# Finer slot tiers for the expert passes, and early attention-side output projection of the first token tiles on different PSUM banks

A Trainium2 kernel in raw Bass, reviewed for correctness before it was run.

## The reference

~~~python
import math
import jax, jax.numpy as jnp
from jax import lax
import numpy as np
D_MODEL = 1024
BATCH = 1
SEQ = 1024
DEPTH = 1
CHUNK = 64
D_MIX = D_MODEL
D_CONV = D_MIX // 2
CONV_GROUPS = 8
CONV_WIDTH = 31
HEAD_DIM = 64
N_HEADS = (D_MIX - D_CONV) // HEAD_DIM
N_KV = 2
GROUP = N_HEADS // N_KV
WINDOW = 128
WINDOW_CHUNKS = WINDOW // CHUNK
IN_COLS = 2 * D_CONV + N_HEADS * HEAD_DIM + 2 * N_KV * HEAD_DIM
N_EXPERTS = 32
TOP_K = 4
D_FF = D_MODEL
SWIGLU_LIMIT = 7.0
SWIGLU_ALPHA = 1.702
EXPERT_BLOCK = 128
EPS = 1e-5
kernel_name = "hybrid_conformer_swa_sink_moe_block"
def rms_norm(x, g):
    xf = x.astype(jnp.float32)
    y = xf * lax.rsqrt(jnp.mean(xf * xf, axis=-1, keepdims=True) + EPS)
    return (y * g.astype(jnp.float32)).astype(x.dtype)
def layer_norm(x, g, b):
    xf = x.astype(jnp.float32)
    mu = jnp.mean(xf, axis=-1, keepdims=True)
    var = jnp.mean(jnp.square(xf - mu), axis=-1, keepdims=True)
    y = (xf - mu) * lax.rsqrt(var + EPS)
    return (y * g.astype(jnp.float32) + b.astype(jnp.float32)).astype(x.dtype)
def conformer_conv_group(a, conv_w, conv_b, ln_g, ln_b):
    val, gate = a[..., :D_CONV], a[..., D_CONV:]
    z = val * jax.nn.sigmoid(gate)
    z = lax.conv_general_dilated(
        z, conv_w[:, None, :].astype(z.dtype), window_strides=(1,),
        padding=[(CONV_WIDTH - 1, 0)],
        dimension_numbers=("NWC", "WIO", "NWC"),
        feature_group_count=D_CONV) + conv_b
    z = layer_norm(z, ln_g, ln_b)
    return jax.nn.silu(z)
def swa_sink_attention(q, k, v, q_norm_g, k_norm_g, sinks):
    B, S, _ = q.shape
    NC = S // CHUNK
    q = rms_norm(q.reshape(B, S, N_HEADS, HEAD_DIM), q_norm_g)
    k = rms_norm(k.reshape(B, S, N_KV, HEAD_DIM), k_norm_g)
    q = q.reshape(B, NC, CHUNK, N_KV, GROUP, HEAD_DIM)
    k = k.reshape(B, NC, CHUNK, N_KV, HEAD_DIM)
    v = v.reshape(B, NC, CHUNK, N_KV, HEAD_DIM)
    def band(t):
        parts = []
        for j in range(WINDOW_CHUNKS - 1, -1, -1):
            shifted = jnp.concatenate([jnp.zeros_like(t[:, :j]), t[:, :NC - j]], axis=1) if j > 0 else t
            parts.append(shifted)
        return jnp.concatenate(parts, axis=2)
    kb, vb = band(k), band(v)
    scale = 1.0 / math.sqrt(HEAD_DIM)
    s = jnp.einsum("bnqhgd,bnkhd->bnhgqk", q, kb,
                   preferred_element_type=jnp.float32) * scale
    chunk_id = jnp.arange(NC)[:, None]
    key_chunk_offset = (WINDOW_CHUNKS - 1) - jnp.arange(WINDOW)[None, :] // CHUNK
    valid = chunk_id >= key_chunk_offset
    s = jnp.where(valid[None, :, None, None, None, :], s, jnp.finfo(jnp.float32).min)
    sink = sinks.astype(jnp.float32).reshape(N_KV, GROUP)[None, None, :, :, None, None]
    m = jnp.maximum(jnp.max(s, axis=-1, keepdims=True), sink)
    e = jnp.exp(s - m)
    p = e / (jnp.sum(e, axis=-1, keepdims=True) + jnp.exp(sink - m))
    o = jnp.einsum("bnhgqk,bnkhd->bnqhgd", p.astype(vb.dtype), vb)
    return o.reshape(B, S, N_HEADS * HEAD_DIM)
def clamped_swiglu_expert(xb, w1, b1, w2, b2):
    h = xb @ w1 + b1
    x_glu = jnp.minimum(h[..., :D_FF], SWIGLU_LIMIT)
    x_lin = jnp.clip(h[..., D_FF:], -SWIGLU_LIMIT, SWIGLU_LIMIT)
    act = x_glu * jax.nn.sigmoid(SWIGLU_ALPHA * x_glu) * (x_lin + 1.0)
    return act @ w2 + b2
def moe(xf, router_w, router_b, w1, b1, w2, b2):
    T, D = xf.shape
    logits = (xf @ router_w).astype(jnp.float32) + router_b.astype(jnp.float32)
    top_val, top_idx = lax.top_k(logits, TOP_K)
    gates = jax.nn.softmax(top_val, axis=-1)
    A = T * TOP_K
    e_flat = top_idx.reshape(A)
    order = jnp.argsort(e_flat, stable=True)
    e_sorted = e_flat[order]
    counts = jnp.bincount(e_flat, length=N_EXPERTS)
    start = jnp.cumsum(counts) - counts
    padded = (counts + EXPERT_BLOCK - 1) // EXPERT_BLOCK * EXPERT_BLOCK
    pad_end = jnp.cumsum(padded)
    pad_start = pad_end - padded
    dest_sorted = pad_start[e_sorted] + (jnp.arange(A) - start[e_sorted])
    n_blocks = -(-A // EXPERT_BLOCK) + N_EXPERTS
    P = n_blocks * EXPERT_BLOCK
    slot_token = jnp.zeros((P,), jnp.int32).at[dest_sorted].set((order // TOP_K).astype(jnp.int32))
    block_expert = jnp.minimum(
        jnp.searchsorted(pad_end, jnp.arange(n_blocks) * EXPERT_BLOCK, side="right"),
        N_EXPERTS - 1)
    def run_block(args):
        tok, e = args
        return clamped_swiglu_expert(xf[tok], w1[e], b1[e], w2[e], b2[e])
    ys = lax.map(run_block, (slot_token.reshape(n_blocks, EXPERT_BLOCK), block_expert))
    ys = ys.reshape(P, D)
    dest = jnp.zeros((A,), jnp.int32).at[order].set(dest_sorted.astype(jnp.int32))
    y_assign = ys[dest].reshape(T, TOP_K, D)
    return jnp.einsum("tk,tkd->td", gates.astype(y_assign.dtype), y_assign)
def setup_inputs(seed: int = 0) -> dict:
    key = jax.random.key(seed)
    ks = jax.random.split(key, 20)
    f32 = jnp.float32
    nrm = lambda k, shape, s: jax.random.normal(k, shape, f32) * s
    return {
        "x": nrm(ks[0], (BATCH, SEQ, D_MODEL), 1.0),
        "norm1_g": 1.0 + nrm(ks[1], (D_MODEL,), 0.02),
        "w_in": nrm(ks[2], (D_MODEL, IN_COLS), D_MODEL ** -0.5),
        "conv_w": nrm(ks[3], (CONV_WIDTH, D_CONV), CONV_WIDTH ** -0.5),
        "conv_b": nrm(ks[4], (D_CONV,), 0.02),
        "conv_ln_g": 1.0 + nrm(ks[5], (D_CONV,), 0.02),
        "conv_ln_b": nrm(ks[6], (D_CONV,), 0.02),
        "q_norm_g": 1.0 + nrm(ks[7], (HEAD_DIM,), 0.02),
        "k_norm_g": 1.0 + nrm(ks[8], (HEAD_DIM,), 0.02),
        "sinks": nrm(ks[9], (N_HEADS,), 1.0),
        "w_out": nrm(ks[10], (D_MIX, D_MODEL), D_MIX ** -0.5),
        "norm2_g": 1.0 + nrm(ks[11], (D_MODEL,), 0.02),
        "router_w": nrm(ks[12], (D_MODEL, N_EXPERTS), D_MODEL ** -0.5),
        "router_b": nrm(ks[13], (N_EXPERTS,), 0.01),
        "w1": nrm(ks[14], (N_EXPERTS, D_MODEL, 2 * D_FF), D_MODEL ** -0.5),
        "b1": nrm(ks[15], (N_EXPERTS, 2 * D_FF), 0.02),
        "w2": nrm(ks[16], (N_EXPERTS, D_FF, D_MODEL), D_FF ** -0.5),
        "b2": nrm(ks[17], (N_EXPERTS, D_MODEL), 0.02),
    }
def reference(x, norm1_g, w_in, conv_w, conv_b, conv_ln_g, conv_ln_b, q_norm_g,
              k_norm_g, sinks, w_out, norm2_g, router_w, router_b, w1, b1, w2, b2):
    B, S, D = x.shape
    h = x
    for _ in range(DEPTH):
        u = rms_norm(h, norm1_g)
        proj = u @ w_in
        c0 = 2 * D_CONV
        c1 = c0 + N_HEADS * HEAD_DIM
        c2 = c1 + N_KV * HEAD_DIM
        conv_out = conformer_conv_group(proj[..., :c0], conv_w, conv_b, conv_ln_g, conv_ln_b)
        attn_out = swa_sink_attention(proj[..., c0:c1], proj[..., c1:c2], proj[..., c2:],
                                      q_norm_g, k_norm_g, sinks)
        mixed = jnp.concatenate([conv_out, attn_out], axis=-1)
        h = h + mixed @ w_out
        v = rms_norm(h, norm2_g).reshape(B * S, D)
        h = h + moe(v, router_w, router_b, w1, b1, w2, b2).reshape(B, S, D)
    return h
_drawn_inputs = setup_inputs
def setup_inputs(seed=0):
    import zlib
    import numpy as np
    out = dict(_drawn_inputs(seed))
    spreads = {}
    factors = {'q_norm_g': 6.055, 'k_norm_g': 3.577, 'sinks': 4.121, 'b1': 5.498, 'b2': 6.289}
    for name, (base, spread) in spreads.items():
        noise = np.random.default_rng([zlib.crc32(name.encode()), seed]).standard_normal(out[name].shape)
        drawn = base * np.exp(spread * noise) if base else spread * noise
        out[name] = __import__('jax').numpy.asarray(drawn.astype(out[name].dtype))
    for name, factor in factors.items():
        out[name] = (out[name] * factor).astype(out[name].dtype)
    return out
~~~

## The kernel before

This version passed the check below.

Parts that the change does not touch are left out, as marked.

~~~python
from contextlib import ExitStack
import numpy as np
import concourse.bass as bass
from concourse import mybir
P = 128
SEQ, D = 1024, 1024
NT = SEQ // P
KD = D // P
D_CONV, WIDTH = 512, 31
CT = D_CONV // P
PAD = WIDTH - 1
HD, NH, NKV = 64, 8, 2
GROUP = NH // NKV
QKV = NH * HD + 2 * NKV * HD
CHUNK = 64
WIN = 3 * CHUNK
NE, TOPK, FF = 32, 4, 1024
MT = FF // P
SLOTS = 256
TIERS = [96, 104, 112, 120, 128, 136, 144, 152, 160, 168, 176, 192, 216, 256]
QMAX = NE + SEQ * TOPK // SLOTS
ROW = D + NE
LIMIT, ALPHA, EPS = 7.0, 1.702, 1e-5
NEG = -1.0e30
HALF = 512
def hybrid_block(nc, x, norm1_g, w_in, conv_w, conv_b, conv_ln_g, conv_ln_b, q_norm_g, k_norm_g, sinks,
                 w_out, norm2_g, router_w, router_b, w1, b1, w2, b2, out):
    f32, bf16, i32, u32 = mybir.dt.float32, mybir.dt.bfloat16, mybir.dt.int32, mybir.dt.uint32
    ALU, ACT, AX = mybir.AluOpType, mybir.ActivationFunctionType, mybir.AxisListType
    ds = bass.ds
    x2 = x.rearrange("b s d -> (b s) d")
    out2 = out.rearrange("b s d -> (b s) d")
    rows_d = nc.dram_tensor("token_rows", [SEQ, ROW], f32, kind="Internal").ap()
    with ExitStack() as ctx:
        ctx.enter_context(nc.allow_non_contiguous_dma(reason="small constants"))
        def sb(name, shape, dt=f32):
            return ctx.enter_context(nc.sbuf_tensor(name, shape, dt))
        def sem(name):
            return ctx.enter_context(nc.semaphore(name))
        KW = 256
        arena = sb("arena", [P, 184 * KW + 192])
        def part(kib, *shape):
            at = int(kib * KW)
            n = int(np.prod(shape))
            flat = arena[:, at:at + n]
            if len(shape) == 1:
                return flat
            if len(shape) == 2:
                return flat.rearrange("p (a b) -> p a b", a=shape[0])
            return flat.rearrange("p (a b c) -> p a b c", a=shape[0], b=shape[1])
        w1_sb = part(0, KD, 2 * FF)
        w2_sb = part(64, MT, D)
        xT = part(96, KD, SLOTS)
        act = part(104, MT, SLOTS)
        yT = part(112, KD, SLOTS)
        g1 = part(120, 2, SLOTS)
# ... lines 57 to 67 left out
        S = part(9.5, NH, WIN)
# ... lines 69 to 77 left out
        w_cv = part(64, KD, 2 * D_CONV)
        w_o = part(64, KD, D)
        uT = part(96, KD, SEQ)
        hb = part(96, 4, D)
        vrow = part(112, 2, ROW)
        zT = part(128, CT, PAD + SEQ)
# ... lines 84 to 88 left out
        hsq = part(121, D)
        cT = part(144.5, CT, SEQ)
        aT = part(160.5, CT, SEQ)
        xin = part(144.5, NT, D)
        kT = part(176.5, CHUNK + SEQ)
# ... lines 94 to 131 left out
        GT = sb("GT", [NE, P])
# ... lines 133 to 141 left out
        tc = sb("tc", [P, 8])
        limits = sb("limits", [P, len(TIERS) - 1])
        diag = sb("diag", [P, 3, 64])
        tabI = sb("tabI", [P, 144], i32)
# ... lines 146 to 154 left out
        def col(c):
            return cols[:, c:c + 1]
        bank = [ctx.enter_context(nc.psum_tensor(f"bank{b}", [P, HALF], f32)) for b in range(8)]
        x_in = [sem(f"x_in{t}") for t in range(NT)]
        wcv_in, wqkv_in, wo_in = sem("wcv_in"), sem("wqkv_in"), sem("wo_in")
        tap_ready, tap_added = sem("tap_ready"), sem("tap_added")
        rows_in, small_in = sem("rows_in"), sem("small_in")
# ... lines 162 to 166 left out
        glu_mm, glu_ev, z_ready = sem("glu_mm"), sem("glu_ev"), sem("z_ready")
        q_mm, kv_mm, q_ev, kv_ev = sem("q_mm"), sem("kv_mm"), sem("q_ev"), sem("kv_ev")
        hss, hrs, qn_ready = sem("hss"), sem("hrs"), sem("qn_ready")
        qt_mm, qt_ev, s_mm, s_ev = sem("qt_mm"), sem("qt_ev"), sem("s_mm"), sem("s_ev")
        m_ready, e_ready, p_ready = sem("m_ready"), sem("e_ready"), sem("p_ready")
        pt_mm, pt_ev, o_mm, o_ev = sem("pt_mm"), sem("pt_ev"), sem("o_mm"), sem("o_ev")
        conv_done, mean_mm, cen_done, csq_done, var_mm = (sem(n) for n in (
            "conv_done", "mean_mm", "cen_done", "csq_done", "var_mm"))
        lvar, lrs, cn_done, sil_act, mix_ready = (sem(n) for n in (
            "lvar", "lrs", "cn_done", "sil_act", "mix_ready"))
        wo_mm, h_ready, h_sq, h_rs, v_ready = (sem(n) for n in ("wo_mm", "h_ready", "h_sq", "h_rs", "v_ready"))
        vt_mm, vt_ev, lg_mm, lg_neg, eg_ready, gate_ready, mask_ready = (sem(n) for n in (
            "vt_mm", "vt_ev", "lg_mm", "lg_neg", "eg_ready", "gate_ready", "mask_ready"))
# ... lines 180 to 193 left out
        FIRST_TAPS = [(1 + 5 * max(i - 2, 0), 1 + 5 * max(i - 1, 0)) for i in range(2 * CT)]
        assert FIRST_TAPS[-1][1] == WIDTH
        N_ROWS, N_SMALL = 10, 4
        ATTN = range(NT)
        block = ctx.enter_context(nc.Block())
        def store_rows(sp, t):
            sp.wait_ge(gate_ready, t + 1)
            sp.dma_start(rows_d[t * P:(t + 1) * P, :], vrow[:, t % 2, :]).then_inc(row_out[t % 2], 16)
            sp.wait_ge(h2_ready, t + 1)
            sp.dma_start(out2[t * P:(t + 1) * P, :], hb[:, t % 4, :]).then_inc(h_out[t % 4], 16)
        def expert(w, e):
            return w[e] if isinstance(e, int) else w[ds(e, 1), :, :].rearrange("e a b -> (e a) b")
        def load_w1(sp, c, e):
            src = expert(w1, e)
            for side in range(2):
                lo = side * FF + c * 256
                sp.dma_start(w1_sb[:, :, lo:lo + 256],
                             src[:, lo:lo + 256].rearrange("(k p) n -> p k n", p=P)).then_inc(w1_in[c], 16)
        def load_w2(sp, c, e):
            src = expert(w2, e)
            sp.dma_start(w2_sb[:, :, c * HALF:(c + 1) * HALF],
                         src[:, c * HALF:(c + 1) * HALF].rearrange("(k p) n -> p k n", p=P)).then_inc(w2_in[c], 16)
        @block.sync
        def _(sp):
# ... lines 218 to 223 left out
                             ).then_inc(wcv_in, 16)
            sp.dma_start(w_qkv, w_in[:, 2 * D_CONV:].rearrange("(k p) n -> p k n", p=P)).then_inc(wqkv_in, 16)
            sp.wait_ge(glu_mm, 2 * CT)
            sp.dma_start(w_o[:, 0:CT, :], w_out[0:D_CONV, :].rearrange("(k p) n -> p k n", p=P)).then_inc(wo_in, 16)
            for g in range(NKV):
                lo = D_CONV + g * GROUP * HD
                sp.dma_start(w_o[g * HD:(g + 1) * HD, CT:KD, :],
                             w_out[lo:lo + GROUP * HD, :].rearrange("(j p) n -> p j n", p=HD)).then_inc(wo_in, 16)
            sp.wait_ge(pt_ev, 3 * NT)
            sp.wait_ge(o_mm, NT)
            sp.wait_ge(z_ready, 2 * CT)
            for c in range(4):
                load_w1(sp, c, 0)
            sp.wait_ge(var_mm, 2)
            sp.dma_start(b2_sb, b2).then_inc(b2_in, 16)
            for t in range(NT):
                if t >= 2:
                    sp.wait_ge(h_ready, t - 1)
                sp.dma_start(xh[:, t % 2, :], x2[t * P:(t + 1) * P, :]).then_inc(xh_in[t % 2], 16)
                if t >= 2:
                    store_rows(sp, t - 2)
            for t in range(NT - 2, NT):
                store_rows(sp, t)
            sp.wait_ge(wo_mm, 2 * NT)
            for c in range(2):
                load_w2(sp, c, 0)
            sp.wait_ge(tab_ready, 1)
            n_pass = sp.value_load(tabI[0:1, 128:129], min_val=NE, max_val=QMAX)
            with sp.Fori(1, n_pass) as q:
                e = sp.value_load(tabI[0:1, ds(q, 1)], min_val=0, max_val=NE - 1)
                for c in range(4):
                    sp.wait_ge(hid_mm, q * MT + (2 * c + 2 - MT))
                    load_w1(sp, c, e)
                for c in range(2):
                    sp.wait_ge(y_mm, q * KD + (4 * c + 4 - KD))
                    load_w2(sp, c, e)
        def by_tier(eng, tier, body, lo=0, hi=len(TIERS)):
            if hi - lo == 1:
                body(TIERS[lo])
                return
            mid = (lo + hi) // 2
            with eng.If(tier < mid):
                by_tier(eng, tier, body, lo, mid)
            with eng.Else():
                by_tier(eng, tier, body, mid, hi)
        def gather(pool, n):
            pool.wait_ge(idx_ready, n)
            pool.sem_inc(pool_past, 1)
            for h in range(2):
                pool.indirect_dma_start(out=gath[:, h, :], out_offset=None, in_=rows_d,
                                        in_offset=bass.IndirectOffsetOnAxis(ap=idx_next[:, h:h + 1], axis=0)
                                        ).then_inc(gath_in, 16)
        def add_rows(pool, h, n, rows=None):
            pool.indirect_dma_start(out=out2, out_offset=bass.IndirectOffsetOnAxis(ap=idx_cur[0:n, h:h + 1], axis=0),
                                    in_=ytok[0:n, h, :] if rows is None else rows, in_offset=None, compute_op=ALU.add).then_inc(added[h], 16)
        def add_pass(pool, n):
            add_rows(pool, 0, min(n, P))
            if n > P:
                add_rows(pool, 1, n - P)
            else:
                add_rows(pool, 1, 2, zeros)
        @block.gpsimd
        def _(pool):
            own = [0]
            def link(ins):
                own[0] += 1
                ins.then_inc(pool_own, 1)
                pool.wait_ge(pool_own, own[0])
            def rsqrt_mean(dst, src, n, done):
                w = src.shape[-1]
                link(pool.tensor_scalar(src, src, 1.0 / n, EPS, ALU.mult, ALU.add))
                pool.tensor_tensor(dst, src, mhalf[:, 0:w], ALU.pow).then_inc(done, 1)
            link(pool.memset(ident[:], 0.0))
            link(pool.affine_select(out=ident[:], in_=ident[:], compare_op=ALU.not_equal, fill=1.0, base=0,
# ... lines 298 to 318 left out
            for dst, pattern, cm in ((iota_s[:], [[1, SLOTS]], 0), (iota_e[:], [[1, NE]], 0),
                                     (tokcode[:, :, 0], [[1, NT]], 0), (tokcode[:, :, 1], [[0, NT]], 1),
                                     (tokid[:], [[P, NT]], 1), (qcol[:], [[0, 1]], 1)):
                link(pool.iota(dst, pattern=pattern, base=0, channel_multiplier=cm,
                               allow_small_or_imprecise_dtypes=True))
            for i, n in enumerate(TIERS[:-1]):
                pool.memset(limits[:, i:i + 1], float(n))
            link(pool.iota(first_rows[:], pattern=[[2, 2]], base=0, channel_multiplier=1))
# ... lines 327 to 332 left out
            for i in range(2 * CT):
                glu(i)
                for j in range(*FIRST_TAPS[i]):
                    pool.wait_ge(tap_ready, j + 1)
                    if j >= 2:
                        pool.wait_ge(tap_added, j - 1)
                    pool.tensor_tensor(cT[:, 0, :], cT[:, 0, :], tapped[j % 2], ALU.add).then_inc(tap_added, 1)
            for s in range(NT):
                pool.wait_ge(hss, s + 1)
# ... lines 342 to 402 left out
        def _(a):
# ... lines 404 to 408 left out
            def rows(v, n):
                return v.rearrange("(r c) -> r c", r=n)
            as_rows = [(rows30[0:8, :], rows(norm1_g, 8)), (rows30[8:16, :], rows(norm2_g, 8)),
                       (rows30[16:20, :], rows(conv_b, 4)), (rows30[20:24, :], rows(conv_ln_g, 4)),
# ... lines 413 to 416 left out
            small = [(rows_b1, b1.rearrange("e (m c) -> (e m) c", c=P).rearrange("(g r) c -> r g c", r=P)),
                     (rw[:], router_w.rearrange("(k p) e -> p k e", p=P)),
                     (sink[:], rows(sinks, 1).to_broadcast([P, NH])),
                     (rb[:], rows(router_b, 1).to_broadcast([P, NE]))]
            assert len(as_rows) == N_ROWS and len(small) == N_SMALL
            for dst, src in as_rows:
                a.dma_start(dst, src).then_inc(rows_in, 16)
            for t in range(NT):
                a.wait_ge(x_in[t], 16)
                if t >= 1:
                    a.wait_ge(xss, t)
                a.activation(sqx, xin[:, t, :], ACT.Square, accum_out=ss[:, 0, t:t + 1]).then_inc(xss, 1)
            for dst, src in small:
                a.dma_start(dst, src).then_inc(small_in, 16)
            a.wait_ge(cols_done, 1)
            for g in range(0, 2 * KD, 2):
# ... lines 433 to 436 left out
            for i in range(2 * CT):
# ... lines 438 to 442 left out
                for j in range(*FIRST_TAPS[i]):
                    z = zT[:, 0, j:j + SEQ]
                    if j == 1:
                        a.wait_ge(z_ready, 2)
                        a.activation(cT[:, 0, :], zT[:, 0, 0:SEQ], ACT.Identity, scale=col(CW), bias=col(CB)
                                     ).then_inc(tap_ready, 1)
                    if j >= 3:
                        a.wait_ge(tap_added, j - 2)
                    a.activation(tapped[j % 2], z, ACT.Copy, scale=col(CW + j)).then_inc(tap_ready, 1)
            def take_q(s):
                a.wait_ge(q_mm, s + 1)
                a.activation(qs[:, 0:HALF], bank[4][:], ACT.Copy)
                a.activation(sq[:, 0:HALF], bank[4][:], ACT.Square).then_inc(q_ev, 1)
            def take_kv(s):
                a.wait_ge(kv_mm, s + 1)
# ... lines 458 to 460 left out
                a.activation(sq[:, HALF:HALF + P], bank[5][:, 0:P], ACT.Square)
                a.activation(vv[:, s, :], bank[5][:, P:2 * P], ACT.Copy).then_inc(kv_ev, 1)
            def take_qT(s):
                a.wait_ge(qt_mm, s + 1)
# ... lines 465 to 472 left out
            def take_PT(s):
                for g in range(NKV):
                    a.wait_ge(pt_mm, 3 * s + g + 1)
                    a.activation(PTc[:, g * GROUP:(g + 1) * GROUP, :],
                                 bank[g][:].rearrange("p (j q) -> p j q", j=GROUP), ACT.Copy).then_inc(pt_ev, 1)
                a.wait_ge(pt_mm, 3 * s + 3)
                a.activation(PTp, bank[2][:].rearrange("p (j q) -> p j q", j=NH), ACT.Copy).then_inc(pt_ev, 1)
            def take_o(s):
                a.wait_ge(o_mm, s + 1)
                a.activation(aT[:, :, s * P:(s + 1) * P], bank[3][:].rearrange("p (j q) -> p j q", j=GROUP), ACT.Copy
                             ).then_inc(o_ev, 1)
            take_kv(0)
            take_q(0)
# ... lines 486 to 498 left out
            for i in range(2 * CT):
                h, c = divmod(i, CT)
                a.wait_ge(cen_done, i + 1)
                a.activation(sqT[:, c, h * HALF:(h + 1) * HALF], cT[:, c, h * HALF:(h + 1) * HALF], ACT.Square
                             ).then_inc(csq_done, 1)
            for h in range(2):
                a.wait_ge(lvar, h + 1)
                a.activation(rln[:, h, :], rln[:, h, :], ACT.Sqrt).then_inc(lrs, 1)
            for i in range(2 * CT):
                h, c = divmod(i, CT)
                a.wait_ge(cn_done, i + 1)
                if i >= 2:
                    a.wait_ge(mix_ready, i - 1)
                src = cT[:, c, h * HALF:(h + 1) * HALF]
                a.activation(sigl[:, i % 2, :], src, ACT.Sigmoid, bias=col(LB + c), scale=col(LG + c))
                a.activation(src, src, ACT.Identity, bias=col(LB + c), scale=col(LG + c)).then_inc(sil_act, 1)
            def h_square(t):
                a.wait_ge(h_ready, t + 1)
                if t >= 1:
                    a.wait_ge(h_sq, t)
                a.activation(hsq, hb[:, t % 4, :], ACT.Square, accum_out=ss[:, 2, t:t + 1]
                             ).then_inc(h_sq, 1)
            def take_vT(t):
# ... lines 522 to 549 left out
        OWN = 32
# ... lines 551 to 602 left out
        def _(v):
# ... lines 604 to 629 left out
            def tap(c, j):
                if j == 0:
                    v.wait_ge(z_ready, 2 * (c + 1))
                    link(v.tensor_scalar(cT[:, c, :], zT[:, c, 0:SEQ], col(CW + c * WIDTH), col(CB + c),
                                         ALU.mult, ALU.add))
                else:
                    link(v.scalar_tensor_tensor(cT[:, c, :], zT[:, c, j:j + SEQ], col(CW + c * WIDTH + j),
                                                cT[:, c, :], ALU.mult, ALU.add))
            def some_taps(n):
                for c, j in taps[:n]:
                    tap(c, j)
                del taps[:n]
            def norm_qk(s):
                v.wait_ge(q_ev, s + 1)
                v.tensor_reduce(ss[:, 1, 0:10], sq.rearrange("p (h d) -> p h d", d=HD), AX.X, ALU.add
                                ).then_inc(hss, 1)
# ... lines 646 to 655 left out
            def softmax_a(s):
                m = (mask_first if s == 0 else mask_rest).unsqueeze(1).to_broadcast([P, 2, WIN])
                if s >= 1:
                    v.wait_ge(p_ready, s)
# ... lines 660 to 682 left out
                some_taps(1)
                if s + 1 < NT:
                    norm_qk(s + 1)
                if s + 1 == NT:
                    some_taps(len(taps))
                    v.sem_inc(conv_done, 1)
                softmax_a(s)
                some_taps(2)
                softmax_b(s)
                some_taps(2)
            for i in range(2 * CT):
                h, c = divmod(i, CT)
                v.wait_ge(mean_mm, h + 1)
                t_ = cT[:, c, h * HALF:(h + 1) * HALF]
                v.tensor_tensor(t_, t_, bank[6 + h][:], ALU.subtract).then_inc(cen_done, 1)
            for h in range(2):
                v.wait_ge(var_mm, h + 1)
                v.tensor_scalar_add(rln[:, h, :], bank[6 + h][:], EPS).then_inc(lvar, 1)
            for i in range(2 * CT):
                h, c = divmod(i, CT)
                if c == 0:
                    v.wait_ge(lrs, h + 1)
                    link(v.reciprocal(rln[:, h, :], rln[:, h, :]))
                t_ = cT[:, c, h * HALF:(h + 1) * HALF]
                v.tensor_tensor(t_, t_, rln[:, h, :], ALU.mult).then_inc(cn_done, 1)
            for i in range(2 * CT):
                h, c = divmod(i, CT)
                v.wait_ge(sil_act, i + 1)
                t_ = cT[:, c, h * HALF:(h + 1) * HALF]
                v.tensor_tensor(t_, t_, sigl[:, i % 2, :], ALU.mult).then_inc(mix_ready, 1)
            def residual(t):
                v.wait_ge(xh_in[t % 2], 16 * (t // 2 + 1))
                if t >= 4:
                    v.wait_ge(h_out[t % 4], 16 * (t // 4))
                for b in range(2):
                    v.wait_ge(wo_mm, 2 * t + b + 1)
                    last = v.tensor_tensor(hb[:, t % 4, b * HALF:(b + 1) * HALF], bank[2 * (t % 2) + b][:],
                                           xh[:, t % 2, b * HALF:(b + 1) * HALF], ALU.add)
                last.then_inc(h_ready, 1)
            def norm_v(t):
                v.wait_ge(h_rs, t + 1)
                if t >= 2:
                    v.wait_ge(row_out[t % 2], 16 * (t // 2))
                v.tensor_scalar(vrow[:, t % 2, 0:D], hb[:, t % 4, :], rs[:, 2, t:t + 1], None, ALU.mult
                                ).then_inc(v_ready, 1)
            def route(t):
                v.wait_ge(lg_mm, t + 1)
                link(v.tensor_tensor(lg[:], bank[6][:, 0:NE], rb[:], ALU.add))
                link(v.max(top8[:], lg[:]))
                v.tensor_scalar_mul(gs[:, 0:1], top8[:, 0:1], -1.0).then_inc(lg_neg, 1)
                link(v.max_index(ix8[:], top8[:], lg[:]))
                link(v.tensor_copy(ixf[:], ix8[:]))
                link(v.tensor_scalar(mk[:, 0, :], iota_e[:], ixf[:, 0:1], None, ALU.is_equal))
                for k in range(1, TOPK):
                    dst = Mf[:, t, :] if k == TOPK - 1 else mk[:, k % 2, :]
                    link(v.scalar_tensor_tensor(dst, iota_e[:], ixf[:, k:k + 1], mk[:, (k - 1) % 2, :],
                                                ALU.is_equal, ALU.add))
                v.tensor_copy(Mb[:, t, :], Mf[:, t, :]).then_inc(mask_ready, 1)
                v.wait_ge(eg_ready, t + 1)
                link(v.tensor_tensor(gg[:], eg[:], Mf[:, t, :], ALU.mult))
                link(v.tensor_reduce(gs[:, 1:2], gg[:], AX.X, ALU.add))
                link(v.reciprocal(gs[:, 2:3], gs[:, 1:2]))
                v.tensor_scalar(vrow[:, t % 2, D:ROW], gg[:], gs[:, 2:3], None, ALU.mult).then_inc(gate_ready, 1)
            def add_b2(t):
                v.wait_ge(b2_mm, t + 1)
                for b in range(2):
                    t_ = hb[:, t % 4, b * HALF:(b + 1) * HALF]
                    last = v.tensor_tensor(t_, t_, bank[4 + b][:], ALU.add)
                last.then_inc(h2_ready, 1)
            for t in range(NT + 1):
                if t < NT:
                    residual(t)
                    norm_v(t)
# ... lines 756 to 767 left out
            def prep(ranks, base):
                return v.tensor_scalar(r8[:], ranks, base, None, ALU.subtract)
            def one_hots():
                for t in range(NT):
# ... lines 772 to 776 left out
            def take_idx():
                halves = idf[:].rearrange("p (h c) -> p c h", c=2)
                return v.tensor_copy(idf[:], bank[6][:, 0:4]), lambda: v.scalar_tensor_tensor(
                    idx_next[:], halves[:, 0], float(P), halves[:, 1], ALU.mult, ALU.add)
            v.wait_ge(idx_mm, 1)
# ... lines 782 to 802 left out
            link(v.tensor_tensor(tc[:, 4:5], tc[:, 2:3], tc[:, 3:4], ALU.subtract))
            link(v.tensor_scalar(tb[:, 0, 0:len(TIERS) - 1], limits[:], tc[:, 4:5], None, ALU.is_lt))
            link(v.tensor_reduce(tc[:, 5:6], tb[:, 0, 0:len(TIERS) - 1], AX.X, ALU.add))
            link(v.tensor_scalar_min(tc[:, 0:1], tc[:, 0:1], float(NE - 1)))
            for i, c in enumerate((0, 5, 3)):
# ... lines 808 to 832 left out
        def pe_pass(pe, q, n, slots_to_tokens, trans_x):
            mm = pe.matmul
            q2, q4, q8 = pe.snap(q * 2), pe.snap(q * 4 + 4), pe.snap(q * 8)
            q16, q32 = pe.snap(q * 16 + 16), pe.snap(q * 32 + 32)
            pe.wait_ge(xt_ev, q4)
            for m in range(MT):
# ... lines 839 to 841 left out
                for side in range(2):
                    lo = side * FF + m * P
                    for k in range(KD):
                        last = mm(bank[m % 2][:, side * SLOTS:side * SLOTS + n], w1_sb[:, k, lo:lo + P],
                                  xT[:, k, 0:n], start=k == 0, stop=k == KD - 1)
                last.then_inc(hid_mm, 1)
                if m == 3:
                    slots_to_tokens(q + 2)
            def down(d, ms):
# ... lines 851 to 854 left out
                for m in ms:
                    if d == 0 or (d == 1 and m == MT - 1):
                        pe.wait_ge(act_ready, q8 + m + 1)
                    last = mm(bank[2 + d % 2][:, 0:n], w2_sb[:, m, d * P:(d + 1) * P], act[:, m, 0:n],
                              start=m == 0, stop=m == MT - 1)
                if MT - 1 in ms:
# ... lines 861 to 899 left out
        def _(pe):
            mm = pe.matmul
            pe.wait_ge(ident_ready, 1)
            pe.wait_ge(rows_in, 16 * N_ROWS)
# ... lines 904 to 908 left out
            for g in range(2 * KD):
# ... lines 910 to 912 left out
                if g >= 2:
                    pe.wait_ge(ut_act if g % 2 == 0 else ut_dve, g // 2)
                for t in range(4):
                    last = pe.transpose(bank[6 + g % 2][:, t * P:(t + 1) * P], xin[:, 4 * h + t, k * P:(k + 1) * P],
# ... lines 917 to 919 left out
            for i in range(2 * CT):
# ... lines 921 to 926 left out
                for side in range(2):
                    for k in range(KD):
                        lo = side * D_CONV + c * P
                        last = mm(bank[2 * (i % 2) + side][:], w_cv[:, k, lo:lo + P], uT[:, k, h * HALF:(h + 1) * HALF],
                                  start=k == 0, stop=k == KD - 1)
                last.then_inc(glu_mm, 1)
# ... lines 933 to 937 left out
            def proj_q(s, ks=range(KD)):
                if s == 0:
                    pe.wait_ge(wqkv_in, 16)
                    pe.wait_ge(cols_done, 1)
                else:
                    pe.wait_ge(q_ev, s)
                for k in ks:
                    last = mm(bank[4][:], uT[:, k, s * P:(s + 1) * P], w_qkv[:, k, 0:HALF], start=k == 0,
                              stop=k == KD - 1)
                if KD - 1 in ks:
                    last.then_inc(q_mm, 1)
            def proj_kv(s):
                if s == 0:
                    pe.wait_ge(wqkv_in, 16)
                    pe.wait_ge(b1_done, 1)
                else:
                    pe.wait_ge(kv_ev, s)
                for k in range(KD):
                    last = mm(bank[5][:, 0:2 * P], uT[:, k, s * P:(s + 1) * P], w_qkv[:, k, HALF:QKV], start=k == 0,
                              stop=k == KD - 1)
                last.then_inc(kv_mm, 1)
# ... lines 959 to 965 left out
                pe.transpose(bank[7][:, 0:P], flat[:, GROUP, :], ident[:]).then_inc(qt_mm, 1)
            def scores(s):
                pe.wait_ge(qt_ev, s + 1)
                if s == 0:
                    pe.wait_ge(glu_ev, 4 * CT)
                for b in range(4):
                    if s >= 1 and b < 3:
                        pe.wait_ge(pt_ev, 3 * (s - 1) + b + 1)
                    if s >= 1 and b == 3:
                        pe.wait_ge(o_ev, s)
                    for h in (2 * b, 2 * b + 1):
                        g, j = divmod(h, GROUP)
                        last = mm(bank[b][:, (h % 2) * WIN:(h % 2 + 1) * WIN], qT[g * HD:(g + 1) * HD, j, :],
                                  kT[g * HD:(g + 1) * HD, s * P:s * P + WIN], start=True, stop=True)
                    last.then_inc(s_mm, 1)
            def trans_p(s):
                pe.wait_ge(p_ready, s + 1)
                for g in range(NKV):
                    for j in range(GROUP):
                        last = pe.transpose(bank[g][:, j * P:(j + 1) * P], prob[:, g * GROUP + j, P:2 * P], ident[:])
                    last.then_inc(pt_mm, 1)
                for h in range(NH):
                    last = pe.transpose(bank[2][:, h * CHUNK:(h + 1) * CHUNK], prob[0:CHUNK, h, 0:P],
                                        ident[0:CHUNK, 0:CHUNK])
                last.then_inc(pt_mm, 1)
            def weigh_v(s):
                pe.wait_ge(pt_ev, 3 * s + 3)
                for g in range(NKV):
                    o = bank[3][g * HD:(g + 1) * HD, :]
                    last = mm(o, vv[:, s, g * HD:(g + 1) * HD], PTc[:, g * GROUP:(g + 1) * GROUP, :],
                              start=True, stop=s == 0)
                    if s >= 1:
                        last = mm(o.rearrange("p (j q) -> p j q", j=GROUP)[:, :, 0:CHUNK],
                                  vv[:, s - 1, g * HD:(g + 1) * HD], PTp[:, g * GROUP:(g + 1) * GROUP, :],
                                  start=False, stop=True)
                last.then_inc(o_mm, 1)
            proj_kv(0)
            proj_q(0)
            for s in ATTN:
                if s + 1 < NT:
                    proj_kv(s + 1)
                trans_q(s)
                if s + 1 < NT:
                    proj_q(s + 1, range(KD - 2))
                if s >= 1:
                    trans_p(s - 1)
                if s + 1 < NT:
                    proj_q(s + 1, [KD - 2, KD - 1])
                if s >= 1:
                    weigh_v(s - 1)
                scores(s)
            def channel_sum(src, ready, done):
                for h in range(2):
                    ready(h)
                    for c in range(CT):
                        last = mm(bank[6 + h][:], ones_ln[:], src[:, c, h * HALF:(h + 1) * HALF], start=c == 0,
                                  stop=c == CT - 1)
                    last.then_inc(done, 1)
            pe.wait_ge(consts, 1)
            pe.wait_ge(conv_done, 1)
            channel_sum(cT, lambda h: pe.wait_ge(qt_ev, NT), mean_mm)
            trans_p(NT - 1)
            weigh_v(NT - 1)
            def out_half(t, part_):
                if part_ == 0:
                    if t == 0:
                        pe.wait_ge(wo_in, 48)
                        pe.wait_ge(pt_ev, 3 * NT)
                        pe.wait_ge(o_ev, NT)
                    if t >= 2:
                        pe.wait_ge(h_ready, t - 1)
                for b in range(2):
                    for i in range(CT):
                        src = (aT if part_ == 0 else cT)[:, i, t * P:(t + 1) * P]
                        k = i + (CT if part_ == 0 else 0)
                        last = mm(bank[2 * (t % 2) + b][:], src, w_o[:, k, b * HALF:(b + 1) * HALF],
                                  start=part_ == 0 and i == 0, stop=part_ == 1 and i == CT - 1)
                    if part_ == 1:
                        last.then_inc(wo_mm, 1)
            out_half(0, 0)
            channel_sum(sqT, lambda h: pe.wait_ge(csq_done, CT * (h + 1)), var_mm)
            out_half(1, 0)
            def trans_gates(u):
                pe.wait_ge(gate_ready, u + 1)
                pe.wait_ge(lvar, 2)
                pe.transpose(bank[7][0:NE, 0:P], vrow[:, u % 2, D:ROW], ident[:]).then_inc(gt_mm, 1)
            def gates_b2(u):
                if u == 0:
                    pe.wait_ge(b2_in, 16)
                else:
                    pe.wait_ge(h2_ready, u)
                pe.wait_ge(vt_ev, 2 * min(u + 2, NT))
                pe.wait_ge(gt_ev, u + 1)
                for b in range(2):
                    last = mm(bank[4 + b][:], GT[:], b2_sb[:, b * HALF:(b + 1) * HALF], start=True, stop=True)
                last.then_inc(b2_mm, 1)
            for t in range(NT + 1):
                if t < NT:
                    if t >= 2:
                        out_half(t, 0)
                if 1 <= t <= NT:
                    u = t - 1
                    pe.wait_ge(v_ready, u + 1)
                    if u >= 2:
                        pe.wait_ge(h2_ready, u - 1)
                    if u == 0:
                        pe.wait_ge(q_ev, NT)
                    for b in range(2):
                        if u >= 1:
                            pe.wait_ge(vt_ev, 2 * u)
                        for k in range(4):
                            c = 4 * b + k
                            last = pe.transpose(bank[4 + b][:, k * P:(k + 1) * P],
                                                vrow[:, u % 2, c * P:(c + 1) * P], ident[:])
                        last.then_inc(vt_mm, 1)
                if t < NT:
                    if t == 0:
                        pe.wait_ge(mix_ready, CT)
                    if t == NT // 2:
                        pe.wait_ge(mix_ready, 2 * CT)
                    out_half(t, 1)
                if t >= 2:
                    trans_gates(t - 2)
                if 1 <= t <= NT:
                    u = t - 1
                    pe.wait_ge(vt_ev, 2 * u + 2)
                    if u == 0:
                        pe.wait_ge(lvar, 2)
                    else:
                        pe.wait_ge(lg_neg, u)
                    for k in range(KD):
                        last = mm(bank[6][:, 0:NE], vT[:, k, :], rw[:, k, :], start=k == 0, stop=k == KD - 1)
                    last.then_inc(lg_mm, 1)
                if t >= 2:
                    gates_b2(t - 2)
            pe.wait_ge(mask_ready, NT)
            pe.wait_ge(h_ready, NT)
            for t in range(NT + 1):
                for u in range(min(t, NT - 1) + 1):
                    own_tile = u == t
                    last = mm(bank[0][:, t * NE:(t + 1) * NE], tri_b[:] if own_tile else ones_b[:], Mb[:, u, :],
                              start=u == 0, stop=u == min(t, NT - 1))
            last.then_inc(rank_mm, 1)
            def slots_to_tokens(n):
                pe.wait_ge(oh_ready, n)
                for h in range(2):
                    for t in range(NT):
                        last = mm(bank[6][:, 2 * h:2 * h + 2], onehot[:, t, h * P:(h + 1) * P], tokcode[:, t, :],
                                  start=t == 0, stop=t == NT - 1)
                last.then_inc(idx_mm, 1)
# ... lines 1116 to 1126 left out
            pe.wait_ge(diag_ready, 1)
            mm(bank[1][:, 0:192], ones_f[:], diag[:].rearrange("p a b -> p (a b)"), start=True, stop=True
               ).then_inc(tab_mm, 1)
            pe.wait_ge(gath_in, 32)
# ... lines 1131 to 1138 left out
_INS = ["x", "norm1_g", "w_in", "conv_w", "conv_b", "conv_ln_g", "conv_ln_b", "q_norm_g", "k_norm_g", "sinks",
        "w_out", "norm2_g", "router_w", "router_b", "w1", "b1", "w2", "b2"]
def kernel(**inputs):
# ... lines 1142 to 1145 left out
    for name in _INS:
        a = np.ascontiguousarray(inputs[name])
        arrays[f"in_{name}"] = a
        args.append(nc.dram_tensor(f"in_{name}", a.shape, mybir.dt.from_np(a.dtype), kind="ExternalInput").ap())
    out = nc.dram_tensor("out", (1, SEQ, D), mybir.dt.float32, kind="ExternalOutput").ap()
    hybrid_block(nc, *args, out)
    r = run_bass_kernel_spmd(nc, [arrays], core_ids=[0])
    return r.results[0]["out"]
~~~

## The change

The expert passes pick their column count from a list of tiers. The list is refined to steps of four between 96 and 160, so that fewer padded columns are multiplied. The attention half of the output projection for tile 0 moves into the last attention step. There it uses banks 4 and 5, which the q and k/v projections have finished with, and fills tensor-engine time spent waiting for softmax. Tiles 1 and 2 then start on banks 2/3 and 0/1 before the normalised convolution is ready.

~~~diff
--- before.py
+++ after.py
@@ -16,9 +16,9 @@
 WIN = 3 * CHUNK
 NE, TOPK, FF = 32, 4, 1024
 MT = FF // P
 SLOTS = 256
-TIERS = [96, 104, 112, 120, 128, 136, 144, 152, 160, 168, 176, 192, 216, 256]
+TIERS = [*range(96, 160, 4), 160, 168, 176, 192, 216, 256]
 QMAX = NE + SEQ * TOPK // SLOTS
 ROW = D + NE
 LIMIT, ALPHA, EPS = 7.0, 1.702, 1e-5
 NEG = -1.0e30
@@ -256,8 +256,10 @@
                     load_w1(sp, c, e)
                 for c in range(2):
                     sp.wait_ge(y_mm, q * KD + (4 * c + 4 - KD))
                     load_w2(sp, c, e)
+        def mixed_bank(t):
+            return 4 if t == 0 else 2 * (t % 2)
         def by_tier(eng, tier, body, lo=0, hi=len(TIERS)):
             if hi - lo == 1:
                 body(TIERS[lo])
                 return
@@ -715,9 +717,9 @@
                 if t >= 4:
                     v.wait_ge(h_out[t % 4], 16 * (t // 4))
                 for b in range(2):
                     v.wait_ge(wo_mm, 2 * t + b + 1)
-                    last = v.tensor_tensor(hb[:, t % 4, b * HALF:(b + 1) * HALF], bank[2 * (t % 2) + b][:],
+                    last = v.tensor_tensor(hb[:, t % 4, b * HALF:(b + 1) * HALF], bank[mixed_bank(t) + b][:],
                                            xh[:, t % 2, b * HALF:(b + 1) * HALF], ALU.add)
                 last.then_inc(h_ready, 1)
             def norm_v(t):
                 v.wait_ge(h_rs, t + 1)
@@ -998,16 +1000,38 @@
                         last = mm(o.rearrange("p (j q) -> p j q", j=GROUP)[:, :, 0:CHUNK],
                                   vv[:, s - 1, g * HD:(g + 1) * HD], PTp[:, g * GROUP:(g + 1) * GROUP, :],
                                   start=False, stop=True)
                 last.then_inc(o_mm, 1)
+            def out_half(t, part_):
+                if part_ == 0:
+                    if t == 0:
+                        pe.wait_ge(wo_in, 48)
+                        pe.wait_ge(q_ev, NT)
+                        pe.wait_ge(kv_ev, NT)
+                        pe.wait_ge(o_ev, 1)
+                    if t == 1:
+                        pe.wait_ge(pt_ev, 3 * NT)
+                        pe.wait_ge(o_ev, NT)
+                    if t >= 3:
+                        pe.wait_ge(h_ready, t - 1)
+                for b in range(2):
+                    for i in range(CT):
+                        src = (aT if part_ == 0 else cT)[:, i, t * P:(t + 1) * P]
+                        k = i + (CT if part_ == 0 else 0)
+                        last = mm(bank[mixed_bank(t) + b][:], src, w_o[:, k, b * HALF:(b + 1) * HALF],
+                                  start=part_ == 0 and i == 0, stop=part_ == 1 and i == CT - 1)
+                    if part_ == 1:
+                        last.then_inc(wo_mm, 1)
             proj_kv(0)
             proj_q(0)
             for s in ATTN:
                 if s + 1 < NT:
                     proj_kv(s + 1)
                 trans_q(s)
                 if s + 1 < NT:
                     proj_q(s + 1, range(KD - 2))
+                if s == NT - 1:
+                    out_half(0, 0)
                 if s >= 1:
                     trans_p(s - 1)
                 if s + 1 < NT:
                     proj_q(s + 1, [KD - 2, KD - 1])
@@ -1025,27 +1049,11 @@
             pe.wait_ge(conv_done, 1)
             channel_sum(cT, lambda h: pe.wait_ge(qt_ev, NT), mean_mm)
             trans_p(NT - 1)
             weigh_v(NT - 1)
-            def out_half(t, part_):
-                if part_ == 0:
-                    if t == 0:
-                        pe.wait_ge(wo_in, 48)
-                        pe.wait_ge(pt_ev, 3 * NT)
-                        pe.wait_ge(o_ev, NT)
-                    if t >= 2:
-                        pe.wait_ge(h_ready, t - 1)
-                for b in range(2):
-                    for i in range(CT):
-                        src = (aT if part_ == 0 else cT)[:, i, t * P:(t + 1) * P]
-                        k = i + (CT if part_ == 0 else 0)
-                        last = mm(bank[2 * (t % 2) + b][:], src, w_o[:, k, b * HALF:(b + 1) * HALF],
-                                  start=part_ == 0 and i == 0, stop=part_ == 1 and i == CT - 1)
-                    if part_ == 1:
-                        last.then_inc(wo_mm, 1)
-            out_half(0, 0)
             channel_sum(sqT, lambda h: pe.wait_ge(csq_done, CT * (h + 1)), var_mm)
             out_half(1, 0)
+            out_half(2, 0)
             def trans_gates(u):
                 pe.wait_ge(gate_ready, u + 1)
                 pe.wait_ge(lvar, 2)
                 pe.transpose(bank[7][0:NE, 0:P], vrow[:, u % 2, D:ROW], ident[:]).then_inc(gt_mm, 1)
@@ -1060,9 +1068,9 @@
                     last = mm(bank[4 + b][:], GT[:], b2_sb[:, b * HALF:(b + 1) * HALF], start=True, stop=True)
                 last.then_inc(b2_mm, 1)
             for t in range(NT + 1):
                 if t < NT:
-                    if t >= 2:
+                    if t >= 3:
                         out_half(t, 0)
                 if 1 <= t <= NT:
                     u = t - 1
                     pe.wait_ge(v_ready, u + 1)
~~~

## The check

The check is the build for the chip, then a run in the instruction-level simulator with its race detector on. The run must end, and the outputs must be finite and agree with the reference within bounds. The ways it can end:

A. it passes
B. a data race: two accesses to the same memory (SBUF, PSUM or DRAM) that nothing orders, a PSUM bank conflict among them
C. a semaphore race: a wait that different increments can meet, or an increment or clear that is not ordered with a wait and can change what the wait sees
D. deadlock or hang: instructions wait on each other for ever, whether the build finds the cycle, the simulator stops, or the run times out
E. NaN or inf turns up in an output or on the way
F. wrong values: finite, but they differ from the reference by more than the check allows
G. a read of memory that was never written or still holds another tile's data, or an access out of bounds
H. the build refuses the kernel: no space, an operand or instruction that the hardware rules do not allow, or a check of the builder such as low-precision accumulation
I. the chip stops the program with an error

## The review, before the run

**Banks 4 and 5, the riskiest move.** `mixed_bank(0)` is 4, so `out_half(0, 0)` opens an accumulation in banks 4 and 5 at s = 7.
- The last earlier users are `proj_q` and `proj_kv`, read by ScalarE in `take_q` and `take_kv`. The new waits `q_ev, NT` and `kv_ev, NT` cover all eight evacuations. The last projections are issued at s = 6.
- From there to `out_half(0, 1)`, the visible tensor work writes other banks. `trans_p` uses 0, 1 and 2, `weigh_v` uses 3, `scores` uses 0–3, both `channel_sum` calls use 6 and 7, `out_half(1, 0)` uses 2/3 and `out_half(2, 0)` uses 0/1. No `start=True` clears the open sums.
- The next writer of banks 4/5 is the `vrow` transpose at u = 0, after `pe.wait_ge(v_ready, 1)`. `norm_v(0)` depends on `h_rs`, hence on `h_ready` from `residual(0)`, which reads `bank[mixed_bank(t) + b]`. The read finishes first.

**Operands of the early projection.**
- `aT[:, :, 0:P]` needs `take_o(0)`, and `o_ev, 1` waits for it. `scores(6)` already waited for `o_ev` 6, and `take_o(6)` cannot start until `weigh_v(6)`, later in PE order. No write to `aT` overlaps this read.
- `w_o` arrives by one plus two DMAs, 3 × 16 = 48, matching `wo_in, 48`. They depend only on `glu_mm`, finished before attention. `w2` overwrites the region only after `wo_mm, 2 * NT`.

**Deadlock at s = 7.** `trans_q(7)` needs the normalised q of step 7, and `norm_qk(7)` waits for `q_ev` 8. The k/v part of `sq` must also be ready by then. The new waits are therefore met by work that needs no later PE instruction.

**Tiles 1 and 2.**
- `out_half(1, 0)` waits for `pt_ev, 3 * NT` and `o_ev, NT`, which releases banks 0–3 and completes `aT`.
- `out_half(2, 0)` follows in program order and inherits both waits. It needs no `h_ready`, because tile 0 no longer occupies banks 0/1.
- Tile 3 reuses tile 1's banks after `h_ready` 2, and tile 4 reuses tile 2's after `h_ready` 3. `if t >= 3: pe.wait_ge(h_ready, t - 1)` is the right count.
- Each tile runs part 0 and part 1 once, so `wo_mm` still totals 16.

**A wait that moved.** PE formerly waited for `o_ev, NT` before issuing the variance sums. Now `var_mm` is issued first. `var_mm` still needs all `csq_done` increments, which ScalarE issues after its attention evacuations. The SP queue also has its own `pt_ev, 3 * NT` and `o_mm, NT` waits.

**Tiers.** The list has 16 + 6 = 22 entries, sorted and ending at 256.
- `limits` takes its width from `len(TIERS) - 1`, now 21. Counting limits below the load still selects the first sufficient tier.
- `by_tier` splits any length correctly, one level deeper.
- The smallest second half is 132 − 128 = 4 rows, safely above the two-row filler used when `n <= P`. Column widths stay within one 256-column side of a bank.
- `add_rows` increments `added[h]` by 16 in each tier, so pass counts do not change.

**Numerics.** The same products accumulate in the same order per tile. Only the bank and the issue time change.

**Least trust.** The wider tier list depends on lines left out: `tb` must hold 21 columns, and registers and code space must suffer 22 bodies on each engine using `by_tier`. `tb[:, 0, 0:len(TIERS) - 1]` most likely sits in a 32-wide expert table. `limits` grows by only 32 bytes per partition. A failure there would be a build refusal or an out-of-bounds access. The visible uses all derive from `len(TIERS)`.

Chances: A 87%, B 4%, C 1%, D 2%, E 0.5%, F 1.5%, G 1%, H 2.5%, I 0.5%.

Forecast: A

## The result

The version passed the check.

## Which parts matter

Each of these was run through the same check:

- the change without its part at lines 20 to 20 (from `TIERS = [96, 104, 112, 120, 128, 136, 144, 152, 160, 168, 176, 192, 21`) of the kernel before: passed the check

## Why

The version holds because each operation that moved still has an earlier instruction releasing its bank, its operands or both. The slips described below were not run.

**Banks 4 and 5 at s = 7.** `out_half(0, 0)` opens tile 0's sums with `start=True` in banks 4 and 5. Their last readers are ScalarE's `take_q` and `take_kv`, and `pe.wait_ge(q_ev, NT)` and `pe.wait_ge(kv_ev, NT)` order the write after all eight evacuations. The final `proj_kv` and `proj_q` stand in trip s = 6, so the matmuls behind these counts stand earlier in PE order. Dropping the `kv_ev` wait would take away the visible edge for bank 5.

**The sums stay open until part 1.** The PSUM page of the Trainium skill says a group's first matmul clears the written-bits of its whole bank in the quadrants it writes. Until `out_half(0, 1)` the visible PE work stays off 4 and 5: attention uses 0–3, both `channel_sum` calls use 6 and 7, tile 1 uses 2 and 3, and tile 2 uses 0 and 1. The `vrow` transposes into 4 and 5 wait for `v_ready`, and on VectorE `norm_v(0)` follows `residual(0)`, which has read both banks.

**Both sides use the same map.** PE and `residual` both index `bank[mixed_bank(t) + b]`. Had VectorE kept `bank[2 * (t % 2) + b]`, tile 0 would have read banks 0 and 1, where tile 2's partial sum lies.

**The shifted `h_ready` guard.** On PE, `out_half(2, 0)` stands before the tile loop and `out_half(0, 1)` stands inside it, later. The old `if t >= 2` would have made the earlier call wait for `h_ready` 1, which needs `wo_mm` from the later one: a deadlock. Tile 2 can skip the wait because tile 0 left banks 0 and 1. Tile 3 waits for 2, which covers `residual(1)` on banks 2 and 3. Tile 4 waits for 3, which covers `residual(2)` on banks 0 and 1.

**Banks 0–3 after attention.** `out_half(1, 0)` waits for `pt_ev, 3 * NT` and `o_ev, NT`. `out_half(2, 0)` follows in PE order and inherits both.

**Weights.** `wo_in, 48` counts one DMA plus two. The sync queue issues them after `glu_mm` and before its own `sp.wait_ge(pt_ev, 3 * NT)`. That order matters. On PE the new `wo_in` wait stands before `trans_p(NT - 1)`. If the sync queue loaded `w_o` after its `pt_ev` wait, PE would wait for a load that waits for a transpose later in PE's own order.

**Attention operand.** `scores(6)` has already waited for `o_ev` 6, so `pe.wait_ge(o_ev, 1)` is met on arrival. Tile 0's columns of `aT` are complete.

**Tiers.** The list has 16 + 6 = 22 entries. `limits` takes its 21 columns from `len(TIERS) - 1`, and the count over `tb[:, 0, 0:len(TIERS) - 1]` has the same width. The run without this part also passed, so the projection change holds with the old tiers too.

**What the evidence does not settle.** There was no run with only the tiers, nor one with any single wait removed. Which tier bodies the run entered is not shown. The width of `tb` and the exact ScalarE order around `take_kv(7)` and `take_o(7)` are in lines left out; only the pass speaks for them.

## On a chip

By the PSUM page of the Trainium skill, two engines that touch one bank and quadrant together raise an error on the chip and can return wrong data. The code's waits keep `residual` and the evacuations apart from PE on the banks that the change touches, but no chip run is shown. Nor is there any evidence on the speed gained, or on the cost of 22 tier bodies.

## The review in hindsight

The forecast was right. Two steps decided it. The first was the trace of banks 4 and 5 from `q_ev`/`kv_ev` through `out_half(0, 1)` to the `v_ready` transposes. The second was the check that tiles 3 and 4 wait for the reader of the bank they reuse.

It also noticed that PE now issues the variance sums before its `o_ev, NT` wait. It found the sync queue's separate `pt_ev` and `o_mm` waits and the `csq_done` path.

One argument was right but brief. For the deadlock at s = 7 it wrote "The k/v part of `sq` must also be ready by then". That rests on `norm_qk`, which reduces all ten heads of `sq` behind its wait on `q_ev`, and on `trans_q(7)` standing before the new waits. PE order adds that `proj_kv(7)` is issued in trip s = 6, but alone it would not show where ScalarE reaches `take_kv(7)`.

It also said that the `w_o` loads "depend only on `glu_mm`". That is correct, but it did not spell out that this rests on their place before the sync queue's `pt_ev` wait.

The width of `tb` was openly given as a guess, because its declaration is left out. The pass raised no fault there.

## What to carry to other kernels

When an accumulation is started earlier, list every writer of its banks up to its closing matmul, because a first matmul clears the written-bits of the whole bank in the quadrants it writes, and then on to the read that empties them, because a later write to the same columns would replace the sums. When one tile's bank changes, change the reader's index too, and recount for each tile whose read frees the bank it takes. For every wait placed earlier on an engine, check that its increment does not depend on an instruction later in that engine's own order, DMA queues included.
